# A change to a kernel

A Trainium2 kernel in raw Bass. Each change is traced through the code before it is run; then its result is given, and at the end why.

## The inputs

From the reference program:

~~~python
D_MODEL = 1024
BATCH = 1
SEQ = 256
DEPTH = 2
CTX_LEN = 256
GRID_W = 64
HEAD_DIM = 64
ROPE_THETA = 10000.0
EPS = 1e-6
NEG_INF = -1e30
D_FF = 2816
N_BRANCH = 4
BRANCH_W = 256
WA_Q_HEADS = 4
WA_KV_HEADS = 2
WA_WINDOW = 128
WA_BLOCK = 128
NA_HEADS = 4
NA_ROWS = 8
NA_COLS = 16
NA_QCOLS = 16
NA_KCOLS = 32
GA_Q_HEADS = 4
GA_KV_HEADS = 2
GA_BLOCK = 128
SSM_HEADS = 4
SSM_HEAD_DIM = 64
SSM_GROUPS = 2
SSM_STATE = 128
SSM_CONV = 5
SSM_CHUNK = 128
SSM_INNER = SSM_HEADS * SSM_HEAD_DIM
SSM_CONV_CH = SSM_INNER + 2 * SSM_GROUPS * SSM_STATE
IN_SIZES = (WA_Q_HEADS * HEAD_DIM, WA_KV_HEADS * HEAD_DIM, WA_KV_HEADS * HEAD_DIM,
            NA_HEADS * HEAD_DIM, NA_HEADS * HEAD_DIM, NA_HEADS * HEAD_DIM,
            GA_Q_HEADS * HEAD_DIM, GA_KV_HEADS * HEAD_DIM, GA_KV_HEADS * HEAD_DIM,
            SSM_INNER, SSM_CONV_CH, 2 * SSM_HEADS,
            N_BRANCH * D_MODEL)
kernel_name = 'hybrid_flow_backbone'
~~~

The reference program's inputs, by name, type and shape:

~~~text
x: float32 [1, 256, 1024]
c: float32 [1, 1024]
ctx: float32 [1, 256, 1024]
c_ctx: float32 [1024]
w_mod: float32 [2, 1024, 9216]
b_mod: float32 [2, 9216]
norm_ffn1: float32 [2, 1024]
ffn1_w_gate: float32 [2, 1024, 2816]
ffn1_w_up: float32 [2, 1024, 2816]
ffn1_w_down: float32 [2, 2816, 1024]
norm_mix: float32 [2, 1024]
w_in: float32 [2, 1024, 6920]
b_gate: float32 [2, 4096]
attn_sink: float32 [2, 4]
na_rpb: float32 [2, 4, 15, 31]
qk_norm_q: float32 [2, 64]
qk_norm_k: float32 [2, 64]
ssm_conv_w: float32 [2, 5, 768]
ssm_conv_b: float32 [2, 768]
ssm_dt_bias: float32 [2, 2, 4]
ssm_a_log: float32 [2, 2, 4]
ssm_d: float32 [2, 4]
ssm_norm: float32 [2, 256]
w_branch: float32 [2, 4, 256, 1024]
w_out: float32 [2, 1024, 1024]
norm_ffn2: float32 [2, 1024]
ffn2_w_gate: float32 [2, 1024, 2816]
ffn2_w_up: float32 [2, 1024, 2816]
ffn2_w_down: float32 [2, 2816, 1024]
final_norm: float32 [1024]
~~~

## The kernel

This version passes the check below. Parts that the changes do not touch are left out, as marked.

~~~python
from contextlib import ExitStack
import math
import numpy as np
import concourse.bass as bass
from concourse import mybir
F32 = mybir.dt.float32
F32R = mybir.dt.float32r
ALU = mybir.AluOpType
ACT = mybir.ActivationFunctionType
AX_X = mybir.AxisListType.X
P = 128
LAYERS = 2
D = 1024
DC = D // P
LAT, CTX = 256, 256
TOK = LAT + CTX
# ... lines 17 to 100 left out
    def done(self, ins, step=None):
        ins.then_inc(self.sem, self.by)
        self.count += self.by
        self.values[self.name, step] = self.count
    def mark(self, step):
        self.values[self.name, step] = self.count
    def wait(self, eng, step):
        eng.wait_ge(self.sem, self.values.get((self.name, step), self.by))
# ... lines 109 to 118 left out
GROUP = 4
MAC_GROUPS = [(0, chunk) for chunk in range(MOD_FIRST, MOD_CHUNKS, GROUP)] + [(1, chunk) for chunk in range(0, MOD_CHUNKS, GROUP)]
MAC_PHASES = {(0, 1): range(0, 14), (0, 2): range(14, 24), (1, 1): range(24, 32)}
def group_streams(g):
    l, chunk = MAC_GROUPS[g]
    return range(1) if l == LAYERS - 1 and chunk >= 5 * DC else range(2)
# ... lines 125 to 172 left out
def build(nc, values, x, c, ctx_tokens, c_ctx, w_mod, b_mod, norm_ffn1, ffn1_w_gate, ffn1_w_up, ffn1_w_down,
# ... lines 174 to 195 left out
    with ExitStack() as ctx:
        def sb(name, shape, dt=F32, where=ctx):
            return where.enter_context(nc.sbuf_tensor(name, shape, dt))
        def signal(name, by=1):
            return Signal(nc, ctx, name, values, by)
        X = sb("X", [P, DC, TOK])
# ... lines 202 to 218 left out
        spread_odd = sb("spread_odd", [P, 2, TOK])
        gstage = sb("gstage", [P, 2, TOK])
# ... lines 221 to 258 left out
            with ExitStack() as mixer:
                K = sb("K", [P, 14, TOK], F32, mixer)
                v_tok = sb("v_tok", [P, 4, 4 * P], F32, mixer)
                x_tok = sb("x_tok", [P, 4, 2 * P], F32, mixer)
                k_swap = sb("k_swap", [P, 2, TOK], F32, mixer)
            with ExitStack() as merge:
                y_hi = sb("y_hi", [P, 8, TOK], F32R, merge)
                y_lo = sb("y_lo", [P, 8, TOK], F32R, merge)
                more_gates = sb("more_gates", [P, 6, TOK], F32, merge)
        with ExitStack() as region:
            x_in = sb("x_in", [P, 4, D], F32, region)
            pack1 = sb("pack1", [P, LAYERS, P], F32, region)
            cond_in = sb("cond_in", [2 * DC, P], F32, region)
            pack2 = sb("pack2", [PACK2, LAYERS, P], F32, region)
            mod_late = [sb(f"mod_late{s}", [P, 2, TOK], F32, region) for s in range(3)]
        bias_rows = nc.dram_tensor("bias_rows", (LAYERS, 4, 2 * ROWS - 1, GRID_W, P), F32, kind="Internal").ap()
        last_gates = nc.dram_tensor("last_gates", (D,), F32, kind="Internal").ap()
        cum_rows = nc.dram_tensor("cum_rows", (LAYERS, 8, TOK), F32, kind="Internal").ap()
        gate_rows = nc.dram_tensor("gate_rows", (LAYERS, STORED, P, TOK), F32, kind="Internal").ap()
        bank = [ctx.enter_context(nc.psum_tensor(f"bank{b}", [P, TOK], F32)) for b in range(8)]
        def mod_rows(j):
            if 4 <= j < 8:
                return raw[j - 4][:, :, :].rearrange("p r c -> p (r c)").rearrange("p (k n) -> p k n", k=2)
            return (mod_early + [None] * 4 + wm + mod_late + wm[0:2])[j][:, :, :]
        def const(name):
            lo, hi = CONST_COLS[name]
            return cst[:, lo:hi]
        def chunk(c):
            return Q[:, QCHUNKS.index(c)] if c in QCHUNKS else K[:, KCHUNKS.index(c)]
        loaded = [ctx.enter_context(nc.semaphore(f"loaded{s}")) for s in range(SLOTS)]
        unit_done = ctx.enter_context(nc.semaphore("unit_done"))
        hi_made = ctx.enter_context(nc.semaphore("hi_made"))
        lo_made = ctx.enter_context(nc.semaphore("lo_made"))
        hi_used = ctx.enter_context(nc.semaphore("hi_used"))
        silu_done = ctx.enter_context(nc.semaphore("silu_done"))
        inner_made = ctx.enter_context(nc.semaphore("inner_made"))
        inner_hi_made = ctx.enter_context(nc.semaphore("inner_hi_made"))
        inner_lo_made = ctx.enter_context(nc.semaphore("inner_lo_made"))
        half_inner = signal("half_inner")
        half_hi = signal("half_hi")
        half_lo = signal("half_lo")
        added = ctx.enter_context(nc.semaphore("added"))
        mod_copied = ctx.enter_context(nc.semaphore("mod_copied"))
        wm_loaded = [signal(f"wm_loaded{s}", 16) for s in range(3)]
        mac_dve = signal("mac_dve")
        mac_pool = signal("mac_pool")
        mac_scaled = signal("mac_scaled")
        mac_folded = signal("mac_folded")
        mac_gathered = signal("mac_gathered")
        mod_turned = ctx.enter_context(nc.semaphore("mod_turned"))
        mod_loaded = [signal(f"mod_loaded{j}", 16) for j in range(MOD_FIRST)]
        start_loads = signal("start_loads", 16)
        const_loads = signal("const_loads", 16)
        cond_loads = signal("cond_loads", 16)
        pack_loads = signal("pack_loads", 16)
        layer_loads = signal("layer_loads", 16)
        bias_loads = signal("bias_loads", 16)
        rows_written = signal("rows_written", 16)
        out_stored = signal("out_stored", 16)
        gate_row_stored = signal("gate_row_stored", 16)
        row_loads = signal("row_loads", 16)
        res_turned = signal("res_turned")
        res_copied = ctx.enter_context(nc.semaphore("res_copied"))
        tokens_done = signal("tokens_done")
        gated = signal("gated")
        res_added = signal("res_added")
        res_squared = signal("res_squared")
        res_scaled = signal("res_scaled")
        res_root = signal("res_root")
        res_summed = signal("res_summed")
        res_inverse = signal("res_inverse")
        acts_finished = ctx.enter_context(nc.semaphore("acts_finished"))
        dves_finished = ctx.enter_context(nc.semaphore("dves_finished"))
        pe_start = signal("pe_start")
        start_copied = signal("start_copied")
        cond_ready = signal("cond_ready")
        vectors = signal("vectors")
        squares = signal("squares")
        summed = signal("summed")
        pooled = signal("pooled")
        sums = signal("sums")
        roots = signal("roots")
        normed = signal("normed")
        h_hi_made = signal("h_hi_made")
        h_made = signal("h_made")
        act_chain = signal("act_chain")
        dve_chain = signal("dve_chain")
        pool_chain = signal("pool_chain")
        projected = signal("projected")
        prep_done = signal("prep_done")
        prep_read = signal("prep_read")
        prepared = signal("prepared")
        act_read = signal("act_read")
        act_prepared = signal("act_prepared")
        conv_out = signal("conv_out")
# ... lines 354 to 418 left out
        spreads = (wa, spread_odd)
# ... lines 420 to 423 left out
        def last_gate(j):
            return (wa[:, 0, :], wa[:, 1, :], gstage[:, 0, :], gstage[:, 1, :])[j % 4]
# ... lines 426 to 455 left out
        inner_first = {}
        n_inner = 0
        for l in range(LAYERS):
            for ffn in (1, 2):
                for part, (_, n) in enumerate(PARTS):
                    inner_first[l, ffn, part] = n_inner
                    n_inner += n
        add_first = {}
        n_add = 0
        for l in range(LAYERS):
            for step in [(1, 0), (1, 1), (1, 2), "out", (2, 0), (2, 1), (2, 2)]:
                add_first[l, step] = n_add
                n_add += sweep_steps(l, step)
        COND_AT = 256 + 2 * PACK2
        def start_chunks(i):
            return (range(0, 2), range(2, 5), range(5, 8), ())[i]
        TURN_AT = 6
        def next_norm(l, name):
            if name == (1, 2):
                return (l, "mix"), TOK
            if name == "out":
                return (l, 2), tokens(l, "ffn2")
            if name == (2, 2):
                return ((l + 1, 1), TOK) if l + 1 < LAYERS else (None, 0)
            return None, 0
        n_roots = {next_norm(l, name)[0]: 3 * l + i for l in range(LAYERS) for i, name in enumerate([(1, 2), "out", (2, 2)])}
        def sum_bank(key, st):
            return bank[4 if key == (0, 1) and st == 1 else 6]
        def row_bank(i):
            return bank[4 + i % 2]
        RES_BANKS = [(0, 0, 4), (0, 1, 5), (1, 0, 7), (1, 1, 6)]
        def token_units(l, part):
            rows = PARTS[part][1]
            return [(first["down", l, 2, part] + j, j // (rows // 2), j % (rows // 2)) for j in range(rows)]
        scaled = (gstage, spread_odd)
        def half_cols(half):
            return slice(half * TOK, (half + 1) * TOK)
        def mod_col(chunk, st):
            return 2 * chunk + st
        def norm_vectors(key):
            return {1: 0, "mix": 1, 2: 2}[key[1]]
        def stream_cols(st):
            return slice(st * LAT, (st + 1) * LAT)
        def next_modulation(l, name, d):
            if name == (1, 2) and d == TURN_AT:
# ... lines 501 to 506 stand in the diff
        mac_after, fold_after, gather_after, mac_slot = {}, {}, {}, {}
        for (l, ffn), groups in MAC_PHASES.items():
            u0 = first["up", l, ffn, 0]
            pace = (first["down", l, ffn, 2] - u0) / len(groups)
            for i, g in enumerate(groups):
                for h in range(DC // 2):
                    mac_slot[g, h] = (i * (DC // 2) + h) % 3
                    mac_after.setdefault(u0 + int(pace * (i + h / (DC // 2))), []).append((g, h))
                at_unit = u0 + int(pace * (i + 1)) + 2
                fold_after.setdefault(at_unit, []).append(g)
                for at_portion in PORTIONS:
                    if at_portion != (0, "in") and portion_group(*at_portion) == g:
                        gather_after[at_unit + 2] = at_portion
        @block.sync
        def _(sp):
            def columns(w, l, col, rows=None, row0=0):
                v = w[l].rearrange("(c p) n -> p c n", p=P)
                if rows is not None:
                    v = v[:, row0:row0 + rows, :]
                return v[:, :, bass.ds(col, P)]
            def load(u, i, per, *sources):
                unit = units[u]
                if u >= SLOTS or not isinstance(i, int):
                    old = units[u - SLOTS + per[0]]
                    if old.kind == "mod":
                        sp.wait_ge(unit_done, SLOTS + unit.slot + 1)
                    else:
                        sp.wait_ge(lo_made, old.product - per[1] + 1 + i * per[1])
                for rows, src in sources:
                    sp.dma_start(raw[unit.slot][:, rows[0]:rows[1], :], src).then_inc(loaded[unit.slot], 16)
            def stage(u0, n, source):
                for j in range(SLOTS):
                    load(u0 + j, 0, (0, 0), *source(j))
                turns = (n - SLOTS) // SLOTS
                if turns > 0:
                    with sp.Fori(1, turns + 1) as i:
                        for j in range(SLOTS):
                            load(u0 + j, i, (SLOTS, SLOTS), *source(i * SLOTS + j))
                for j in range(SLOTS * (turns + 1), n):
                    load(u0 + j, 0, (0, 0), *source(j))
            cond_loads.done(sp.dma_start(cond_in[0:DC, :], c.rearrange("a (r c) -> (a r) c", c=P)))
            cond_loads.done(sp.dma_start(cond_in[DC:2 * DC, :], c_ctx.rearrange("(r c) -> r c", c=P)), "all")
            for l in range(LAYERS):
                if l == 0:
# ... lines 551 to 623 left out
        def _(pe):
# ... lines 625 to 757 left out
                        psum, hi, lo = banks[which][:, cols], h_hi[:, k, cols], h_lo[:, k, cols]
                        if which > 0 and (st, k) == (0, 0):
                            pe.wait_ge(hi_made, units[u].product + 1)
                        pe.matmul(psum, w_hi[s][:, k, :], hi, start=(k == 0), stop=False)
                        mm = pe.matmul(psum, w_hi[s][:, k, :], lo, start=False, stop=False)
                        if k == DC - 1 and last:
                            mm.then_inc(hi_used, 1)
                        if which > 0 and (st, k) == (0, 0):
                            pe.wait_ge(lo_made, units[u].product + 1)
                        mm = pe.matmul(psum, w_lo[s][:, k, :], hi, start=False, stop=(k == DC - 1))
                        if k == DC - 1 and last:
                            mm.then_inc(unit_done, 1)
            def h_rhs(n):
                return lambda k: (h_hi[:, k, 0:n], h_lo[:, k, 0:n])
            def sum_squares(key, st):
                cols = stream_cols(st)
                (summed if key == (0, 1) else pooled).wait(pe, (key, DC - 2, st))
                pe.matmul(sum_bank(key, st)[:, cols], const("ones"), wb[:, 1, cols], start=True, stop=False)
                squares.wait(pe, (key, DC - 1, st))
                mm = pe.matmul(sum_bank(key, st)[:, cols], const("ones"), wa[:, (DC - 1) % 2, cols], start=False, stop=True)
                sums.done(mm, (key, st))
            def modulation(i, j):
                mod_loaded[4 * i + j].wait(pe, None)
                if j == 0 and i >= 2:
                    pe.wait_ge(mod_copied, i - 1)
                two = mod_rows(4 * i + j)
                for k in (2 * j, 2 * j + 1):
                    rows = slice(32 * (k % 4), 32 * (k % 4) + 32)
                    mm = pe.matmul(row_bank(i)[rows, :], cact[:, k, :], two[:, k % 2, :], start=(k < 4), stop=(k >= 4))
                mm.then_inc(unit_done, 1)
            def turn_modulation(i):
                pe.wait_ge(mod_copied, i + 1)
                for q in range(GROUP):
                    c = mod_col(4 * i + q, 0)
                    mm = pe.matmul(bank[7][:, c:c + 2], scores[:, i % 2, q * P:(q + 1) * P], const("pick2"), start=True, stop=True)
                mm.then_inc(mod_turned, 1)
            def run_on(times):
                for _ in range(times):
                    pe.matmul(bank[5][:, 0:2 * P], const("ident"), cst[:, 0:2 * P], start=True, stop=True)
            def gather_macs(u):
                at_portion = gather_after.get(u)
                if at_portion is None:
                    return
                l, portion = at_portion
                r0, r1 = PORTIONS[at_portion][0:2]
                g = portion_group(l, portion)
                n = len(group_streams(g))
                vectors.wait(pe, {(0, "gate"): (0, "in"), (0, "rest"): (0, "gate"), (1, "in"): (0, "rest"), (1, "rest"): (1, "in")}[at_portion])
                mac_folded.wait(pe, g)
                for q in range(4):
                    rows = slice(32 * q, 32 * q + 32)
                    into = bank[7][rows, 2 * r0:2 * r1].rearrange("p (c s) -> p c s", s=2)[:, :, 0:n]
                    part = mac_parts[:, 0:n, 4 * r0:4 * r1].rearrange("p s (c q) -> p c s q", q=4)[:, :, :, q]
                    mm = pe.matmul(into, const("pick32"), part, start=True, stop=True)
                mac_gathered.done(mm, at_portion)
            def up(l, ffn, part, n):
                u0, c0 = first["up", l, ffn, part], inner_first[l, ffn, part]
                for i in range(PARTS[part][1] // 2):
                    if part == 0 and i == 0:
                        for j in range(2):
                            pe.wait_ge(silu_done if j == 0 else inner_made, c0)
                        first_quad(u0, n, (l, ffn))
                        if by_tokens(l, (ffn, part)):
                            roots.wait(pe, ((l, ffn), 0))
                            turn_residual(3)
                        continue
                    for j in range(4):
                        if i > 0:
                            read = silu_done if j % 2 == 0 else inner_made
                            pe.wait_ge(read, i * 2 + (c0 + j // 2 - 1))
                        product(*at(u0, j, i), bank[j][:, 0:n], DC, h_rhs(n))
                        gather_macs(u0 + 4 * i + j)
            def between(l, name, d):
                key, n = next_norm(l, name)
                if key and (l, name) in HALVED and d == DC:
                    sum_squares(key, 0)
                if key and (l, name) not in HALVED and d == DC - 1:
                    sum_squares(key, 0)
            def turn_residual(i):
                t, half, b = RES_BANKS[i]
                for k in range(4):
                    mm = pe.transpose(bank[b][:, k * P:(k + 1) * P], X[:, 4 * half + k, t * P:(t + 1) * P], const("ident"))
                res_turned.done(mm, b)
            def down_by_tokens(l, part):
                rows = PARTS[part][1]
                last_part = part == len(PARTS) - 1
                before = inner_first[l, 2, part]
                if part == 0:
                    pe.wait_ge(res_copied, len(RES_BANKS))
                for u, half, a in token_units(l, part):
                    s = w_slot[units[u].product]
                    wide_hi, wide_lo = (w[s][:, :, :].rearrange("p r c -> p (r c)").rearrange("p (k n) -> p k n", k=2) for w in (w_hi, w_lo))
                    pe.wait_ge(hi_made, units[u].product + 1)
                    last = last_part and a == rows // 2 - 1
                    def hi_terms(t):
                        for k in range(2):
                            c = 2 * a + k
# ... lines 855 to 1145 left out
        def _(act):
# ... lines 1147 to 1155 left out
            def root(key, psum_signal, step, psum, dst, scale):
                psum_signal.wait(act, step)
                roots.done(act.activation(dst, psum, ACT.Sqrt, bias=eps_col[0:psum.shape[0], 0:1], scale=scale), key)
# ... lines 1159 to 1191 left out
                            if ends_in_halves(l, ffn, part, 4 * i + j):
                                half_inner.wait(act, (l, ffn, part))
                                half_hi.done(act.activation(inner_hi[:, 2 * i + 1, 0:LAT], wb[:, 1, 0:LAT], ACT.Copy), (l, ffn, part))
                                cols = slice(LAT, n)
                            act.wait_ge(inner_made, i * 2 + (c + 1))
                            act.activation(inner_hi[:, bass.ds(i * 2 + j // 2, 1), cols], wb[:, (j // 2) % 2:(j // 2) % 2 + 1, cols],
                                           ACT.Copy).then_inc(inner_hi_made, 1)
                        scale_rows(u0 + 4 * i + j)
                        if by_tokens(l, (ffn, part)) and part == 0 and 4 <= 4 * i + j <= 7:
                            copy_residual(4 * i + j - 4)
                for i in range(PARTS[part][1] // 2):
                    body(i)
            def copy_residual(at_bank):
                t, half, b = RES_BANKS[at_bank]
                res_turned.wait(act, b)
                act.activation(res[:, t, half_cols(half)], bank[b][:, :], ACT.Copy).then_inc(res_copied, 1)
            def square_tokens(t, half):
                res_added.wait(act, (t, half))
                res_squared.done(act.activation(wa[:, t, :], res[:, t, half_cols(half)], ACT.Square, accum_out=ssq[:, t, half:half + 1]), (t, half))
            def token_splits(l, part):
                last_part = part == len(PARTS) - 1
                for j, (u, half, a) in enumerate(token_units(l, part)):
                    if last_part and j == 0:
                        act.activation(early_root[:, 7:8], eps_col[:, 0:1], ACT.Sqrt)
                    split_hi(act, w_next[units[u].product])
                    if last_part and j in (4, 5):
                        square_tokens(j - 4, 0)
                if last_part:
                    for t in range(2):
                        square_tokens(t, 1)
                        res_summed.wait(act, t)
                        res_squared.wait(act, (t, 1))
                        res_root.done(act.activation(ssq[:, t, 1:2], ssq[:, t, 1:2], ACT.Sqrt, bias=ssq[:, t, 2:3], scale=1.0 / D), t)
                    for t in range(2):
                        res_inverse.wait(act, t)
                        res_scaled.wait(act, (t, 0))
                        act.activation(res[:, t, half_cols(0)], scaled[0][:, t, :], ACT.Identity, scale=ssq[:, t, 3:4]).then_inc(acts_finished, 1)
            def scale_rows(u):
                for g, h in mac_after.get(u, ()):
                    if 1 not in group_streams(g):
                        continue
                    slot = mac_slot[g, h]
                    wm_loaded[slot].wait(act, (g, h))
                    for k in (2 * h, 2 * h + 1):
                        if k == 0:
                            if g >= 2:
                                mac_folded.wait(act, g - 2)
                            dst = mac_acc[g % 2][:, 1, :]
                        else:
                            if k >= 5:
                                mac_pool.wait(act, (g, k - 4))
                            elif g > 0:
                                mac_pool.wait(act, (g - 1, DC - 1))
                            dst = mac_scratch(k)
                        mac_scaled.done(act.activation(dst, wm[slot][:, k % 2, :], ACT.Identity, scale=cact[:, k, 1:2]), (g, k))
            def copy_modulation(i):
                act.wait_ge(unit_done, first["mod"] + 4 * i + 4)
                if i >= 2:
                    act.wait_ge(mod_turned, i - 1)
                act.activation(scores[:, i % 2, :], row_bank(i)[:, :], ACT.Copy).then_inc(mod_copied, 1)
            def block_splits(l, name, u0):
                key, n = next_norm(l, name)
                halved = (l, name) in HALVED
                for d in range(sweep_steps(l, name)):
                    if key and d == 0:
                        act.activation(early_root[:, n_roots[key]:n_roots[key] + 1], eps_col[:, 0:1], ACT.Sqrt)
                    split_hi(act, w_next[units[u0 + d].product])
                    if units[u0 + d].product == narrow - 3:
                        split_hi(act, narrow)
                    if key:
                        act.wait_ge(added, add_first[l, name] + d + 1)
                        square(key, d % DC, d // DC)
                        if halved and d == sweep_steps(l, name) - 1:
                            n = units[u0 + d].product + 3
                            if n - 2 in quads:
                                split_hi(act, n)
                        if halved and d == DC:
                            norm_root(key, 0)
                        if halved and d >= DC:
                            norm_hi(key, d - DC, 0)
                    scale_rows(u0 + d)
            def prepare(l, step, i):
                if step == "square":
                    c = NORMED[i]
                    n = in_tokens(l, c)
                    projected.wait(act, (l, c))
                    if i >= 2:
                        prep_done.wait(act, (l, "qk", i - 2))
                    squares.done(act.activation(wa[:, i % 2, 0:n], chunk(c)[:, 0:n], ACT.Square), (l, "qk", i))
                elif step == "qk":
                    n = in_tokens(l, NORMED[i])
                    prep_done.wait(act, (l, "qk", i))
                    if i >= 1:
                        prepared.wait(act, (l, "qk", i - 1))
                    act_read.done(act.activation(rstd[:, 0:n], bank[5][:, 0:n], ACT.Sqrt, bias=eps_col[:, 0:1], scale=1.0 / HD), (l, "qk", i))
# ... lines 1287 to 1324 left out
            for l in range(LAYERS):
# ... lines 1326 to 1385 left out
                def open_gate(idx, written, psum):
                    k, d = idx // DC, idx % DC
                    act.wait_ge(unit_done, written + 1)
                    if idx < STORED:
                        if idx >= 2:
                            gates_stored[idx % 2].wait(act, (l, idx - 2))
                        dst = gstage[:, idx % 2, :]
                    else:
# ... lines 1394 to 1399 left out
                        dst = last_gate(d)
                    gate_open.done(act.activation(dst[:, 0:n], psum, ACT.Tanh, scale=0.5,
# ... lines 1402 to 1424 left out
                def decays(step, g, s):
                    st = s // 2
                    for hh in range(2):
# ... lines 1428 to 1430 left out
                        if s >= 2:
                            spread.wait(act, (l, g))
                            for r, dst in enumerate((decay_f, decay_b)):
                                decayed.done(act.activation(dst[hh][:, 0:LAT], spreads[hh][:, r, 0:LAT], ACT.Exp,
                                                            bias=tct[:, s % 2, 4 * r + h:4 * r + h + 1]), (l, one))
                        if not (last_layer and st == 1):
                            for r, dst in enumerate((decay_f, decay_b)):
                                decay_arg.wait(act, (l, one, r))
                                decayed.done(act.activation(dst[hh][:, st * LAT:(st + 1) * LAT],
# ... lines 1440 to 1519 left out
        def _(dve):
# ... lines 1521 to 1553 left out
                    norm_invert(key, st)
                    for k in range(DC + 1):
                        if k < DC:
                            norm_scale(key, k, st)
                        if k >= 1:
                            norm_lo(key, k - 1, st)
                        if quad == narrow and k == 2:
                            split_lo(dve, quad + 3)
            def up(l, ffn, part, n):
                u0, c0 = first["up", l, ffn, part], inner_first[l, ffn, part]
                n0 = units[u0].product
                def body(i):
                    straight = isinstance(i, int)
                    for j in range(4):
                        _, ii, per = at(u0, j, i)
                        c = c0 + j // 2
                        b = (j // 2) % 2
                        split_lo(dve, w_next[n0 + 4 * i + j])
                        if j % 2 == 1:
                            dve.wait_ge(unit_done, u0 + j + 1 + i * 4)
                            dve.wait_ge(silu_done, i * 2 + (c + 1))
                            if not (straight and c + 2 * i < 2):
                                dve.wait_ge(inner_lo_made, i * 2 + (c - 1))
                            cols = slice(0, n)
                            if ends_in_halves(l, ffn, part, 4 * i + j):
                                half_inner.done(dve.tensor_tensor(wb[:, 1, 0:LAT], bank[3][:, 0:LAT], wa[:, 1, 0:LAT], ALU.mult), (l, ffn, part))
                                cols = slice(LAT, n)
                            dve.tensor_tensor(wb[:, b, cols], bank[j][:, cols], wa[:, b, cols], ALU.mult).then_inc(inner_made, 1)
                            if ends_in_halves(l, ffn, part, 4 * i + j):
                                half_hi.wait(dve, (l, ffn, part))
                                half_lo.done(dve.tensor_tensor(inner_lo[:, 2 * i + 1, 0:LAT], wb[:, 1, 0:LAT],
                                                               inner_hi[:, 2 * i + 1, 0:LAT].bitcast(F32), ALU.subtract), (l, ffn, part))
                        if j % 2 == 1:
                            dve.wait_ge(inner_hi_made, i * 2 + (c + 1))
                            at_chunk = bass.ds(i * 2 + j // 2, 1)
                            dve.tensor_tensor(inner_lo[:, at_chunk, cols], wb[:, b:b + 1, cols],
                                              inner_hi[:, at_chunk, cols].bitcast(F32), ALU.subtract).then_inc(inner_lo_made, 1)
                        multiply_add(u0 + 4 * i + j)
                        fold_macs(u0 + 4 * i + j)
                for i in range(PARTS[part][1] // 2):
                    body(i)
                    if (l, ffn, part, i) == (0, 1, 0, 3):
                        modulation_vectors(0, "gate")
            def multiply_add(u):
# ... lines 1598 to 1607 stand in the diff
                            ins = dve.tensor_scalar(acc, row, cact[:, k, 0:1], None, ALU.mult)
                        else:
                            mac_dve.wait(dve, (g, k - 1))
                            ins = dve.scalar_tensor_tensor(out=acc, in0=row, scalar=cact[:, k, 0:1], in1=acc, op0=ALU.mult, op1=ALU.add)
                        mac_dve.done(ins, (g, k))
            def fold_macs(u):
                for g in fold_after.get(u, ()):
# ... lines 1615 to 1625 stand in the diff
                for d in range(sweep_steps(l, name)):
                    late = halved and DC < d < sweep_steps(l, name) - 1
                    narrow_end = key and not halved and d >= DC - 2
                    if not halved and not narrow_end:
                        split_lo(dve, w_next[units[u0 + d].product])
                    for args in next_modulation(l, name, d):
                        modulation_vectors(*args)
                    dve.wait_ge(unit_done, u0 + d + 1)
                    for st in [d // DC] if halved else streams(n):
                        ins = dve.scalar_tensor_tensor(out=X[:, d % DC, stream_cols(st)], in0=bank[4 + d % 2][:, stream_cols(st)],
                                                       scalar=gatev[:, gate_i, d % DC, st:st + 1],
                                                       in1=X[:, d % DC, stream_cols(st)], op0=ALU.mult, op1=ALU.add)
                    ins.then_inc(added, 1)
                    if halved and not late or narrow_end:
                        split_lo(dve, w_next[units[u0 + d].product])
                    if units[u0 + d].product == narrow - 3:
                        split_lo(dve, narrow)
                    if halved and d == DC:
                        norm_invert(key, 0)
                    if halved and d >= DC:
                        norm_scale(key, d - DC, 0)
                        if d > DC:
                            norm_lo(key, d - DC - 1, 0)
                    if late:
                        split_lo(dve, w_next[units[u0 + d].product])
                    multiply_add(u0 + d)
                    fold_macs(u0 + d)
                if halved:
                    norm_lo(key, DC - 1, 0)
            def tokens_ready(t, half):
                if (t, half) == (0, 0):
                    row_loads.wait(dve, "all")
                    dve.wait_ge(res_copied, len(RES_BANKS))
                if t == 0:
                    tokens_done.wait(dve, (t, half))
                else:
                    dve.wait_ge(unit_done, token_units(LAYERS - 1, 2)[4 * half + 3][0] + 1)
            def gate_tokens(t, half):
                tokens_ready(t, half)
                gated.done(dve.tensor_tensor(wb[:, t, :], bank[4 + 2 * t + half][:, :], gate_all[:, half_cols(half)], ALU.mult), (t, half))
            def add_tokens(t, half):
                part = res[:, t, half_cols(half)]
                gated.wait(dve, (t, half))
                res_added.done(dve.tensor_tensor(part, part, wb[:, t, :], ALU.add), (t, half))
# ... lines 1670 to 1704 left out
            def modulation_vectors(l, portion):
# ... lines 1706 to 1713 left out
                halves = group_streams(portion_group(l, portion)) if portion != "in" else range(2)
# ... lines 1715 to 1726 left out
            def prepare(l, step, i):
                if step in ("v", "rope", "x", "tok", "cum", "tot", "cumtok"):
                    prep_done.wait(dve, (l, step, i))
                if step == "conv":
# ... lines 1731 to 1734 left out
                    acc = wb[:, i % 2, 0:nn].rearrange("p (s t) -> p s t", t=LAT)
                    for j in range(CONV):
                        src = padded[i % 2][:, 0:nn // LAT, j:j + LAT]
                        w = vec2[:, l, V_CONVW + 6 * j + i:V_CONVW + 6 * j + i + 1]
                        if j == 0:
                            ins = dve.tensor_scalar(acc, src, w, None, ALU.mult)
                        else:
                            ins = dve.scalar_tensor_tensor(out=acc, in0=src, scalar=w, in1=acc, op0=ALU.mult, op1=ALU.add)
# ... lines 1743 to 1753 left out
                elif step == "rope":
# ... lines 1755 to 1757 left out
                    work = gstage[:, i % 2, 0:LAT]
# ... lines 1759 to 1791 left out
            for l in range(LAYERS):
# ... lines 1793 to 1830 left out
                def bound(t):
                    br, i, st, qt = tasks[t]
                    nk = TOK if st == 0 else CTX
                    for hh in range(2):
# ... lines 1835 to 1840 left out
                        link(dve.reduce_max(smax[:, s, 0:1], bank[hh][:, 0:nk], AX_X))
# ... lines 1842 to 1960 left out
                    if st == 1:
                        split_lo(dve, w_next[units[first["branch", l, DC - 1]].product])
                    cols = stream_cols(st)
                    h_hi_made.wait(dve, (l, "merged", DC - 1, st))
                    h_made.done(dve.tensor_tensor(h_lo[:, DC - 1, cols], Q[:, DC - 1, cols], h_hi[:, DC - 1, cols].bitcast(F32), ALU.subtract),
                                (l, "merged", DC - 1, st))
                if nq == LAT:
                    split_lo(dve, w_next[units[first["branch", l, DC - 1]].product])
                add_block(l, "out", first["out", l], nq, 1)
                n = tokens(l, "ffn2")
                norm_block((l, 2), range(1) if last_layer else range(1, 2), units[first["up", l, 2, 0]].product)
                for part in range(len(PARTS)):
                    up(l, 2, part, n)
                    if by_tokens(l, (2, part)):
                        token_block(l, part)
                    else:
                        add_block(l, (2, part), first["down", l, 2, part], n, 2)
        @block.gpsimd
        def _(pool):
            pool.memset(eps_col[:, :], EPS)
            pool.memset(tokf[:, :, :], 0.0)
            pool.memset(tokb[:, :, :], 0.0)
            cleared.done(pool.memset(cact[:, :, :], 0.0), "all")
            def write_bias_row(i):
                l, h = i // 4, i % 4
                row = na_rpb[l, h, NA_ROWS - ROWS, 0:1]
                src = bass.AP(row.tensor, row.offset, [[2 * NA_COLS - 1, 2 * ROWS - 1], [0, GRID_W], [1, P]])
                rows_written.done(pool.dma_start(bias_rows[l, h], src), "all")
            def accumulate(l, ffn):
                groups = MAC_PHASES[l, ffn]
                pairs = [(g, h) for g in groups for h in range(DC // 2)]
                if ffn == 2:
                    merged_last.wait(pool, (l, streams(tokens(l, "merge"))[-1]))
                def load(i):
                    g, h = pairs[i]
                    layer, chunk = MAC_GROUPS[g]
                    wm_loaded[i % 3].done(pool.dma_start(
                        wm[i % 3][:, :, :], w_mod[layer].rearrange("(k p) n -> p k n", p=P)[:, 2 * h:2 * h + 2, chunk * P:(chunk + GROUP) * P]), (g, h))
                if groups[0] == 0:
                    pool.wait_ge(mod_turned, MOD_FIRST // 4)
                else:
                    mac_dve.wait(pool, (groups[0] - 1, DC - 1))
                    mac_pool.wait(pool, (groups[0] - 1, DC - 1))
                for i in range(3):
                    load(i)
                for i, (g, h) in enumerate(pairs):
                    if 1 in group_streams(g):
                        acc = mac_acc[g % 2][:, 1, :]
                        for k in (2 * h, 2 * h + 1):
                            if k == 0:
                                continue
                            if k > 1:
                                mac_pool.wait(pool, (g, k - 1))
                            mac_scaled.wait(pool, (g, k))
                            mac_pool.done(pool.tensor_tensor(acc, acc, mac_scratch(k), ALU.add), (g, k))
                    if i + 3 < len(pairs):
                        if 1 in group_streams(g):
                            mac_scaled.wait(pool, (g, 2 * h + 1))
                        mac_dve.wait(pool, (g, 2 * h + 1))
                        load(i + 3)
                    if (l, ffn) == (0, 1) and i % 4 == 3 and 16 <= i < 48:
                        write_bias_row(i // 4 - 4)
            def small_loads(l):
                if l > 0:
                    y_made.wait(pool, (l - 1, 7))
                layer_loads.done(pool.dma_start(sink8[:, :], attn_sink[l:l + 1, :].to_broadcast([P, 4])))
                layer_loads.done(pool.dma_start(dtv[:, 0:1], ssm_dt_bias[l].rearrange("a (b o) -> (a b) o", o=1)))
                layer_loads.done(pool.dma_start(dtv[:, 1:2], ssm_a_log[l].rearrange("a (b o) -> (a b) o", o=1)))
                layer_loads.done(pool.dma_start(wdt_raw[:, :, :], w_in[l].rearrange("(c p) n -> p c n", p=P)[:, :, DT_COL:GATE_COL]), l)
            def neighbourhood_bias(l):
                const_loads.wait(pool, "all")
                if l == 0:
                    rows_written.wait(pool, "all")
                else:
                    merged_last.wait(pool, (l - 1, streams(tokens(l - 1, "merge"))[-1]))
                for h in range(4):
                    for qr in range(ROWS):
                        t, a = qr // 2, qr % 2
                        src = bass.AP(bias_rows.tensor, bias_rows[l, h, ROWS - 1 - qr, 0, NA_COLS - 1:NA_COLS].offset,
                                      [[P - 1, GRID_W], [GRID_W * P, ROWS], [1, GRID_W]])
                        bias_loads.done(pool.dma_start(
                            nbias[a * GRID_W:(a + 1) * GRID_W, h, t, :].rearrange("p (r c) -> p r c", r=ROWS), src), l)
                bias_loads.wait(pool, l)
                convolved.wait(pool, (l, 4))
                tiles = [(h, t) for h in range(4) for t in range(2)]
                for h, t in tiles:
                    pool_chain.done(pool.tensor_tensor(nbias[:, h, t, :], nbias[:, h, t, :], const("nvalid"), ALU.mult), (l, h, t))
                for h, t in tiles:
                    pool_chain.wait(pool, (l, h, t))
                    bias_ready.done(pool.tensor_tensor(nbias[:, h, t, :], nbias[:, h, t, :], const("nneg"), ALU.add), l)
            def mixer_transfers(l):
                n = tokens(l, "q")
                tasks = attention_tasks(l == LAYERS - 1)
                for i in (1, 0):
                    prepared.wait(pool, (l, "rope", ROTATED.index(SWAPPED[i])))
                    for rows in range(2):
# ... lines 2057 to 2079 left out
                for idx in range(STORED):
# ... lines 2081 to 2084 left out
                    gates_stored[idx % 2].done(pool.dma_start(gate_rows[l, idx, :, 0:n], gstage[:, idx % 2, 0:n]), (l, idx))
# ... lines 2086 to 2160 left out
~~~

## The check

Each version is built for the chip and then run in the instruction-level simulator with its race detector on. The run must end, and the outputs must be finite and agree with the reference within bounds. A version can fail by a data race, a semaphore race, a deadlock, NaN or inf, wrong values, a read of memory that it has not written, or a refusal by the build. The simulator fills memory that was never written with NaN and refuses most reads of bytes that still belong to an earlier tile. The race detector takes semaphore waits and drains, with what follows from them, as order. Queue order serves between TensorE's matmuls and transposes, except in the row-tile case below; on another engine it does not order a compute instruction's write after an earlier compute instruction's read, whatever the distance. It also counts as data races, when nothing orders them, two engines on one PSUM bank and 32-partition quadrant, reads included; two matmuls from different row tiles of one tiling mode into one bank and quadrant; and two Pool instructions in which different Q7 cores both read or both write the same 16 partitions, the cores being counted from each operand's start partition. A wait on an engine's compute instruction covers its earlier compute instructions. Most reads of SBUF or PSUM bytes last written under another tensor's name are refused, padding included.

## Change 1, to the kernel above

~~~diff
--- before.py
+++ after.py
@@ -501,6 +501,7 @@
                 return [(l, "rest")]
             return [(l + 1, "in")] if name == (2, 2) and d == TURN_AT and l + 1 < LAYERS else []
         mac_acc = (gstage, spread_odd)
+        lat_acc = bank[6][:, :]
         def mac_scratch(k):
             return (scores[:, 0, :], scores[:, 1, :], probs[:, 0, :], probs[:, 1, :])[k % 4]
         mac_parts = probs_t[:, :, :].rearrange("p a b -> p (a b)")[:, 0:2 * 4 * MOD_CHUNKS].rearrange("p (s b) -> p s b", s=2)
@@ -1598,10 +1599,10 @@
                 for g, h in mac_after.get(u, ()):
                     l, chunk0 = MAC_GROUPS[g]
                     slot = mac_slot[g, h]
-                    acc = mac_acc[g % 2][:, 0, :]
+                    acc = lat_acc
                     wm_loaded[slot].wait(dve, (g, h))
-                    if h == 0 and g >= 2:
-                        mac_folded.wait(dve, g - 2)
+                    if h == 0 and g >= 1:
+                        mac_folded.wait(dve, g - 1)
                     for k in (2 * h, 2 * h + 1):
                         row = wm[slot][:, k % 2, :]
                         if k == 0:
@@ -1615,11 +1616,12 @@
                     at_block = 4 * MAC_GROUPS[g][1]
                     n = len(group_streams(g))
                     mac_dve.wait(dve, (g, DC - 1))
+                    mac_folded.done(dve.reduce_sum(mac_parts[:, 0, at_block:at_block + 4 * GROUP],
+                                                   lat_acc.rearrange("p (b r) -> p b r", r=32), AX_X, apply_transpose=True), g)
                     if n == 2:
                         mac_pool.wait(dve, (g, DC - 1))
-                    mac_folded.done(dve.reduce_sum(mac_parts[:, 0:n, at_block:at_block + 4 * GROUP],
-                                                   mac_acc[g % 2][:, 0:n, :].rearrange("p s (b r) -> p s b r", r=32), AX_X,
-                                                   apply_transpose=True), g)
+                        mac_folded.done(dve.reduce_sum(mac_parts[:, 1, at_block:at_block + 4 * GROUP],
+                                                       mac_acc[g % 2][:, 1, :].rearrange("p (b r) -> p b r", r=32), AX_X, apply_transpose=True), g)
             def add_block(l, name, u0, n, gate_i):
                 key, _ = next_norm(l, name)
                 halved = (l, name) in HALVED
~~~

### Trace

1. The hunks, in the diff's order.
 - Hunk 1 adds `lat_acc = bank[6][:, :]`, a PSUM view [128, 512] fp32, 2 KiB per partition, one whole bank.
 - Hunk 2, in `multiply_add`: the stream-0 accumulator becomes `lat_acc` for every group instead of `mac_acc[g % 2][:, 0, :]`. The guard changes from `g >= 2` with `mac_folded.wait(dve, g - 2)` to `g >= 1` with `mac_folded.wait(dve, g - 1)`.
 - Hunk 3, in `fold_macs`: one `reduce_sum` over n streams becomes one from `lat_acc` into `mac_parts[:, 0, ...]`. If n == 2, another follows from `mac_acc[g % 2][:, 1, :]` into `mac_parts[:, 1, ...]`. Each increments `mac_folded`.

2. Operands of the new accumulator. `dve.tensor_scalar(acc, row, ...)` reads SBUF `wm` and writes fp32 PSUM. `scalar_tensor_tensor(out=acc, in0=row, ..., in1=acc)` has one tensor input in SBUF and one in PSUM. The Trainium skill's PSUM page allows VectorE 4-byte writes there and at most one tensor input from PSUM; the pointer scalar `cact[:, k, 0:1]` does not count. The elementwise forms are legal.

3. Operands of the folds. `lat_acc.rearrange("p (b r) -> p b r", r=32)` is [128, 16, 32], and the output slice has 4 * GROUP = 16 columns, so the shapes agree. The source is one bank and the only tensor input. Whether `apply_transpose=True` takes a PSUM source is something the Trainium skill does not say, and no printed line refuses it. This point stays open at a small weight.

4. Does anything else use bank 6 while a group accumulates? The printed users are `sum_bank(key, st)`, which gives bank 6 for most norms, `RES_BANKS`, and `gate_tokens`, whose `bank[4 + 2 * t + half]` is bank 6 for t = 1, half = 0.
 - `RES_BANKS` and `gate_tokens` belong to the token path. The `token_units` helper is for ffn 2, `tokens_ready` names LAYERS - 1, and MAC_PHASES has no (1, 2).
 - `up` uses `bank[j]` with j = 0 to 3, the additions read `bank[4 + d % 2]`, `run_on` writes bank 5, and gathers write bank 7. None is bank 6.
 - The `banks` list of `first_quad` and the mixer's banks are left out and cannot be checked.

5. Does `sum_squares` meet a late fold? The last group of a phase folds at `u0 + int(pace * len(groups)) + 2`. By the definition of pace this is `first["down", l, ffn, 2] + 2` (up to rounding), so d = 2 of the last down block. PE reaches `sum_squares` at d = DC - 1 or d = DC and first waits `pooled` for (key, DC - 2, st). The printed ACT side takes squares after `act.wait_ge(added, ...)`. The increment of `added` for d = 6 is on DVE, behind the fold at d = 2. The lines that increment `pooled` are left out, but `squares.wait(pe, (key, DC - 1, st))` in the same function covers the second matmul in the same way. No conflict appears from the printed lines.

6. Does the first MAC of a phase overwrite bank 6 before ACT has read the norm sum? DVE runs `norm_invert(key, st)` in `norm_block` before `up`. Its body is left out. It uses what `roots` produces from the PSUM sum, so an order is likely, though not shown.

7. Counts of `mac_folded`. A two-stream group now adds 2 and a one-stream group adds 1. `done` stores `self.values[self.name, step] = self.count`, so the later reduce overwrites the entry for g. Every waiter on g therefore waits for both folds. After g = 0 the value is 2, after g = 1 it is 4. PE in `gather_macs`, ACT at `mac_folded.wait(act, g - 2)` and DVE all use the table. Both increments are on DVE, one engine, so no second source can meet a wait. The counting is consistent.

8. The stream-1 side: ACT overwrites `mac_acc[g % 2][:, 1, :]` at k = 0 after `mac_folded.wait(act, g - 2)`. That value now includes the second reduce, which is the one that reads it. The read waits `mac_pool.wait(dve, (g, DC - 1))`. This closes.

9. The new wait is `mac_folded.wait(dve, g - 1)`, and its increment comes from DVE itself. Question: is the fold of g - 1 ahead of the first MAC of g on DVE's stream? The tables give:
 - MAC (g, h) at `u0 + int(pace * (i + h / (DC // 2)))`
 - fold of g at `u0 + int(pace * (i + 1)) + 2`

 In phase (0, 1), group 0 has i = 0 and folds at u0 + int(pace) + 2. Group 1 has i = 1, and its h = 0 lies at u0 + int(pace * 1) = u0 + int(pace). The fold is two units later than the MAC, whatever pace is.

10. With numbers: 22 d_ff chunks give 44 up units. If each of the two earlier down parts has 8 units, pace is 60 / 14 = 4.28. PARTS is left out, so this only illustrates. MACs of group 0 fall at u0 + 0, 1, 2, 3. MAC (1, 0) falls at u0 + 4, and fold 0 at u0 + 6.
 A middle trip, i = 6: fold of 6 at int(29.99...) + 2 or int(30) + 2, MAC (7, 0) at the same int without the 2. The last pair of the phase, i = 12 and 13, has the same gap. At g = 14 the previous fold lies in the earlier phase, so only in-phase neighbours are affected.

11. DVE's program order. `up` issues `multiply_add(u0 + 4 * i + j)` then `fold_macs(u0 + 4 * i + j)` for growing u, and `add_block` does the same with `u0 + d`. So DVE reaches `multiply_add(u0 + int(pace))` with g = 1, h = 0, and waits for `mac_folded` to reach group 0's value, 2. At that point no fold has been issued and the semaphore is 0. The two increments lie behind the wait on the same in-order stream. No other printed engine increments `mac_folded`.

12. Could the old guard have had this problem? It waited for g - 2, whose fold stands at the start of g - 1 plus 2. With pace about 4 that is before the start of g. The two accumulators let group g start while g - 1 awaited its fold. The single `lat_acc` removes that slack while the fold schedule keeps its +2.

13. Effects on the others: DVE stops, so `inner_made` and `inner_lo_made` stop, PE waits in `up` at its next `inner_made` wait, and ACT waits for `inner_made`. Pool waits at `mac_dve`. The run cannot end.

14. Weighing. The self-wait of steps 9 to 11 holds on every schedule and is met in the first up phase of layer 0, at group 1. The open points, the transposed reduce from PSUM and the unprinted bank 6 users, are only possibilities. The forecast is a deadlock on DVE at `mac_folded.wait(dve, g - 1)` with g = 1.

Verdict before the run: it deadlocks (chance of passing: 2 in 100).

### Result

The version deadlocked.

~~~text
DeadlockException: Deadlock detected!
simulate(): machine quiescent with 24 timeline(s) still parked — deadlock:
  core 0 I-108: parked on SemWait { wait: SyncWait { sync_type: semaphore, id: 106, ant_name: Some("lo_made"), wait_mode: sem_ge_reg, wait_value: None, wait_reg: Some("SP_tmp_85") }, receive_overhead_ns: 0 }
  core 0 I-14827: parked on SemWait { wait: SyncWait { sync_type: semaphore, id: 109, ant_name: Some("inner_made"), wait_mode: sem_ge_imm, wait_value: Some(3), wait_reg: None }, receive_overhead_ns: 8 }
  core 0 I-1689: parked on SemWait { wait: SyncWait { sync_type: semaphore, id: 106, ant_name: Some("lo_made"), wait_mode: sem_ge_imm, wait_value: Some(8), wait_reg: None }, receive_overhead_ns: 29 }
[cut]
~~~

## Trying a fix

Steps 9 to 11 found this fault. The first lines agree: `inner_made` never reaches 3 and `lo_made` stops short of 8, both supplied by DVE; its own park is in the cut part. Fold g - 1 must precede MAC (g, 0) on DVE.

~~~diff
--- before.py
+++ after.py
@@ -515,5 +515,5 @@
                     mac_after.setdefault(u0 + int(pace * (i + h / (DC // 2))), []).append((g, h))
                 at_unit = u0 + int(pace * (i + 1)) + 2
-                fold_after.setdefault(at_unit, []).append(g)
+                fold_after.setdefault(at_unit - 2, []).append(g)
                 for at_portion in PORTIONS:
                     if at_portion != (0, "in") and portion_group(*at_portion) == g:
@@ -1590,6 +1590,6 @@
                             dve.tensor_tensor(inner_lo[:, at_chunk, cols], wb[:, b:b + 1, cols],
                                               inner_hi[:, at_chunk, cols].bitcast(F32), ALU.subtract).then_inc(inner_lo_made, 1)
+                        fold_macs(u0 + 4 * i + j)
                         multiply_add(u0 + 4 * i + j)
-                        fold_macs(u0 + 4 * i + j)
                 for i in range(PARTS[part][1] // 2):
                     body(i)
@@ -1651,6 +1651,6 @@
                     if late:
                         split_lo(dve, w_next[units[u0 + d].product])
+                    fold_macs(u0 + d)
                     multiply_add(u0 + d)
-                    fold_macs(u0 + d)
                 if halved:
                     norm_lo(key, DC - 1, 0)
~~~

Fold g - 1 now shares the unit of MAC (g, 0) and is issued first. With a pace of at least 4, likely but resting on PARTS, the last MAC of g - 1 lies in an earlier unit, so the fold waits for nothing behind it. Gathers keep their units. The new risk is DVE waiting sooner for Pool and ACT; neither appears to need later DVE work. The transposed reduce from PSUM and hidden users of bank 6 remain possible second faults. Chance of passing: 77 in 100.

The patched version passed the check.

The pass confirms that issuing fold g - 1 ahead of MAC (g, 0) cures the deadlock, and that the transposed `reduce_sum` reads PSUM in the simulator; the patched version was not run on a chip. The pace rested on the left-out PARTS. The patch gives up the stream-1 fold's two units of slack before DVE waits for Pool. Splitting off that fold under its own signal could keep them.

## Why change 1 failed

The deciding rule is that an engine's wait cannot be met by an increment that the same engine issues later. It follows from DVE's program order in the code and from the Trainium skill's PSUM page, which calls the VectorE queue strict FIFO. Before the change, two accumulators and a wait for g - 2 protected these lines. A chip would hang too (not run).

The trace in hindsight. The forecast of a deadlock was right, for the right cause: step 9 found the gap of two units and step 11 the self-wait.

Step 13's "PE waits in `up` at its next `inner_made` wait" is likely wrong. In that phase c0 is 0, so PE's first unmet `inner_made` wait is for 3, at i = 2, j = 1. The parked `lo_made` wait for 8 suggests that PE stopped earlier, at product 7, though the message names no engine. The parked `inner_made` wait for 3 then fits ACT, whose wait at i = 1, j = 1 is for `i * 2 + (c + 1)` = 3.

Step 10 took PARTS from a guess; the parked value 3 agrees with its unit u0 + 4. Steps 4 to 6 rested partly on left-out lines. The patched version settles, for the simulator only, step 3's transposed reduce from PSUM and the use of bank 6 with the earlier folds. The fold of bank 6 at the position of step 5, two units into the last down block, was never reached by a run.

To carry over. When a double-buffered accumulator becomes single and its guard moves from g - 2 to g - 1, compare the issue position of the releasing instruction with the new wait; on one in-order engine the release must be issued first.
